# A change to a kernel

A Trainium2 kernel in Tile. Each change is traced through the code before it is run; then its result is given, and at the end why.

## The inputs

From the reference program:

~~~python
D_MODEL = 1024
BATCH = 1
SEQ = 256
DEPTH = 1
SSM_GROUP = 16
SSM_STATE = 64
SSM_WIDTH = D_MODEL // 2
SSM_GROUPS = SSM_WIDTH // SSM_GROUP
HEAD_DIM = 64
N_HEADS = D_MODEL // HEAD_DIM
N_KV = N_HEADS // 4
HPG = N_HEADS // N_KV
ATTN_WIDTH = N_HEADS * HEAD_DIM
KV_WIDTH = N_KV * HEAD_DIM
CMP_BLOCK = 32
CMP_STRIDE = 16
CMP_HIDDEN = 4 * HEAD_DIM
SLC_BLOCK = 64
SLC_TOPK = 16
WINDOW = 512
Q_CHUNK = 64
FORCED_SCORE = 1e4
IN_WIDTH = ATTN_WIDTH + 6 * KV_WIDTH + 3 * N_HEADS + SSM_WIDTH + 2 * D_MODEL
N_GROUPS = 4
EXP_PER_GROUP = 8
N_EXPERTS = N_GROUPS * EXP_PER_GROUP
TOPK_IN_GROUP = 2
D_EXPERT = D_MODEL // 4
MOE_BLOCK = 128
EPS = 1e-6
NEG = -1e30
kernel_name = "hybrid_s5_nsa_hmoe_adaln"
~~~

The reference program's inputs, by name, type and shape:

~~~text
x: float32 [1, 256, 1024]
c: float32 [1, 1024]
ada_w: float32 [1, 1024, 6144]
ada_b: float32 [1, 6144]
norm1_g: float32 [1, 1024]
w_in: float32 [1, 1024, 5168]
ssm_lam_re: float32 [1, 32, 64]
ssm_lam_im: float32 [1, 32, 64]
ssm_log_dt: float32 [1, 32]
ssm_b_re: float32 [1, 32, 64, 16]
ssm_b_im: float32 [1, 32, 64, 16]
ssm_c_re: float32 [1, 32, 16, 64]
ssm_c_im: float32 [1, 32, 16, 64]
ssm_d: float32 [1, 32, 16]
ssm_w_glu: float32 [1, 512, 512]
ssm_w_o: float32 [1, 512, 1024]
nsa_cmp_pos: float32 [1, 2, 32, 64]
nsa_cmp_w1: float32 [1, 2, 2048, 256]
nsa_cmp_w2: float32 [1, 2, 256, 64]
nsa_w_o: float32 [1, 1024, 1024]
w_out: float32 [1, 1024, 1024]
norm2_g: float32 [1, 1024]
moe_w_group: float32 [1, 1024, 4]
moe_b_group: float32 [1, 4]
moe_w_expert: float32 [1, 1024, 32]
moe_b_expert: float32 [1, 32]
moe_w_gate: float32 [1, 32, 1024, 256]
moe_w_up: float32 [1, 32, 1024, 256]
moe_w_down: float32 [1, 32, 256, 1024]
final_g: float32 [1024]
~~~

## The kernel

This version passes the check below. Parts that the changes do not touch are left out, as marked.

~~~python
import math
from contextlib import ExitStack, nullcontext
import concourse.bass as bass
import concourse.tile as tile
from concourse import mybir
from concourse.bass import ds
from concourse._compat import with_exitstack
F32 = mybir.dt.float32
F32R = mybir.dt.float32r
BF16 = mybir.dt.bfloat16
AF = mybir.ActivationFunctionType
ALU = mybir.AluOpType
AX = mybir.AxisListType
PSUM = bass.MemoryType.PSUM
L = 256
D = 1024
EPS = 1e-6
NEG = -1e30
PI = math.pi
MAGIC = 12582912.0
GELU_C = math.sqrt(2.0 / math.pi)
CAP = 64
NE = 32
NW = 4
BLOCKS = [(e, 2, 64) for e in range(0, NW, 2)] + [(e, 4, 32) for e in range(NW, NE, 4)]
GROUPS = [BLOCKS[i:i + 2] for i in range(0, len(BLOCKS), 2)]
NA, NE_, ND, NF, NG = 5, 1, 3, 5, 3
POOL_LO = (("vs", 0), ("vs", 1), ("q1", 0))
_PK = {}
# ... lines 30 to 37 left out
NPK = _n
# ... lines 39 to 41 left out
WIN = ["ks", "kw", "vs", "vw", "q0", "q1", "q2", "q3",
       "ga0", "gs0", "ga1", "gs1", "ga2", "gs2", "ga3", "gs3"]
@with_exitstack
def hybrid(ctx: ExitStack, tc: tile.TileContext, A, out, dbg=None, stop=None):
    nc = tc.nc
    V, S, G, T = nc.vector, nc.scalar, nc.gpsimd, nc.tensor
    if dbg is None:
        def dbg(name, ap):
            return None
    def f32(ap):
        return ap.bitcast(F32)
    cp = ctx.enter_context(tc.tile_pool(name="cp", bufs=1))
    ringA = ctx.enter_context(tc.tile_pool(name="ringA", bufs=NA))
    rings = [ringA]
    turn = [0]
    def set_rings(pools):
        rings[:] = pools
        turn[0] = 0
    def room(name, e, shape, pool=None):
        if pool is None:
            pool = rings[turn[0] % len(rings)]
            turn[0] += 1
        t = pool.tile([128, 2048], F32, name=f"{name}{e}", tag="w")
        n = 1
        for s_ in shape:
            n *= s_
        v = t[:, :n]
        return v.rearrange("p (a b) -> p a b", a=shape[0]) if len(shape) == 2 else v
    def load(src, shape, name, pool=None):
        v = room(name, "", shape, pool)
        nc.sync.dma_start(v, src)
        return v
    prs = ctx.enter_context(ExitStack())
    proj = prs.enter_context(tc.tile_pool(name="proj", bufs=1))
    ssm_stack = ctx.enter_context(ExitStack())
    sp = ssm_stack.enter_context(tc.tile_pool(name="sp", bufs=1, side="right"))
    wps = ctx.enter_context(ExitStack())
    wp = wps.enter_context(tc.tile_pool(name="wp", bufs=1, side="right"))
    prep = ctx.enter_context(ExitStack())
    pp = prep.enter_context(tc.tile_pool(name="pp", bufs=1, side="right"))
    pas, pbs = ctx.enter_context(ExitStack()), ctx.enter_context(ExitStack())
    psa = pas.enter_context(tc.tile_pool(name="psa", bufs=1, space=PSUM, side="right"))
    psb = pbs.enter_context(tc.tile_pool(name="psb", bufs=1, space=PSUM))
    def bank(nm, tag):
        return (psa if tag in ("mm", "o") else psb).tile([128, 512], F32, name=nm, tag=tag, bufs={"mm": 2, "s": 3, "pt": 2, "o": 1}[tag])
    pk = cp.tile([128, NPK1], F32, name="pk")
    x = cp.tile([128, 2, D], F32, name="x")
# ... lines 89 to 92 left out
    pkb = pp.tile([128, 1024], F32, name="pkb")
    win = {}
    def load_win(nm):
        if nm not in win:
            win[nm] = load(A["win"][WIN.index(nm)], [8, 256], f"win_{nm}")
# ... lines 98 to 108 left out
    rb = cp.tile([1, 36], F32, name="rb")
    nc.sync.dma_start(rb, A["rb"])
    def P(name):
        a, b = _PK[name]
        return pk[:, a:b] if b <= NPK1 else pkb[:, a - NPK1:b - NPK1]
    Vc = sp.tile([128, 16, 2, 160], F32, name="Vc")
    V.memset(Vc, 0.0)
    bw = pp.tile([128, 16, 2, 128], F32, name="bw")
    V.memset(bw, 0.0)
    ident = cp.tile([128, 128], F32, name="ident")
    G.memset(ident, 1.0)
    G.affine_select(out=ident, in_=ident, compare_op=ALU.is_equal, fill=0.0, base=0, pattern=[[-1, 128]], channel_multiplier=1)
    identb = cp.tile([128, 128], BF16, name="identb")
    V.tensor_copy(identb, ident)
    I32 = mybir.dt.int32
    itok = pp.tile([128, 128], I32, name="itok", tag="it")
    G.iota(itok, pattern=[[1, 4], [4, 32]], base=0, channel_multiplier=0)
    tk = pp.tile([128, 128], F32, name="tk")
    V.tensor_copy(tk, itok)
    iq = cp.tile([128, 1], I32, name="iq")
    G.iota(iq, pattern=[[0, 1]], base=0, channel_multiplier=4)
    tq = cp.tile([128, 1], F32, name="tq")
# ... lines 131 to 133 left out
    icmp = cp.tile([128, 16], I32, name="icmp")
    G.iota(icmp, pattern=[[16, 16]], base=31, channel_multiplier=0)
    cend = cp.tile([128, 16], F32, name="cend")
    V.tensor_copy(cend, icmp)
    mask0 = cp.tile([128, 272], BF16, name="mask0")
# ... lines 139 to 142 left out
    maskc1 = cp.tile([128, 16], BF16, name="maskc1")
    V.tensor_scalar(cend, cend, -128.0, None, op0=ALU.add)
    V.tensor_scalar(maskc1, cend, tq, NEG, op0=ALU.is_gt, op1=ALU.mult)
    V.memset(maskc1[:, 15:16], NEG)
    rowv = cp.tile([128, 1], F32, name="rowv")
    V.tensor_scalar(rowv, tq, 31.0, None, op0=ALU.is_ge)
    onesb = cp.tile([128, 128], BF16, name="onesb")
    V.memset(onesb, 1.0)
    ltri = cp.tile([128, 128], BF16, name="ltri")
    G.affine_select(out=ltri, in_=onesb, compare_op=ALU.is_gt, fill=0.0, base=0, pattern=[[1, 128]], channel_multiplier=-1)
    it1 = pp.tile([128, 256], I32, name="it1", tag="it")
    G.iota(it1, pattern=[[1, 256]], base=1, channel_multiplier=0)
    itok1 = cp.tile([128, 256], F32, name="itok1")
    V.tensor_copy(itok1, it1)
    desc = cp.tile([128, 8], F32, name="desc")
    V.tensor_scalar(desc, itok1[:, 0:8], -1.0, 9.0, op0=ALU.mult, op1=ALU.add)
    tok1 = cp.tile([128, 2, 2], F32, name="tok1")
    for b in range(2):
        V.tensor_scalar(tok1[:, b], tq.to_broadcast([128, 2]), 128.0 * b + 1.0, None, op0=ALU.add)
    def rsqrt1(o, last, part, pool, nm):
        v_ = pool.tile([128, 1], F32, name=nm + "v")
        h_ = pool.tile([128, 1], F32, name=nm + "h")
        t_ = pool.tile([128, 1], F32, name=nm + "t")
        V.tensor_scalar(v_, last, part, 1.0 / D, op0=ALU.add, op1=ALU.mult)
        V.tensor_scalar(h_, last, part, -0.5 / D, op0=ALU.add, op1=ALU.mult)
        V.tensor_scalar(o.bitcast(I32), v_.bitcast(I32), -0.5, 1597463007.0, op0=ALU.mult, op1=ALU.add)
        for _ in range(3):
            V.scalar_tensor_tensor(t_, o, h_, o, op0=ALU.mult, op1=ALU.mult)
            V.scalar_tensor_tensor(o, t_, 1.5, o, op0=ALU.add, op1=ALU.mult)
    mp = cp
    csb = mp.tile([128, 8, 32], F32, name="csb")
    ct = mp.tile([128, 8], F32, name="ct")
    S.activation(ct, P("c"), AF.Tanh, scale=0.5)
    V.tensor_scalar(ct, ct, 0.5, 0.5, op0=ALU.mult, op1=ALU.add)
    V.tensor_mul(ct, ct, P("c"))
    V.tensor_copy(csb, ct.unsqueeze(2).to_broadcast([128, 8, 32]))
    scr = sp.tile([128, 4480], F32, name="scr")
    xn = scr[:, 0:2048].rearrange("p (b d) -> p b d", b=2)
    xnT = scr[:, 2048:4096].rearrange("p (k t) -> p k t", k=8)
    ss = mp.tile([128, 2], F32, name="ss")
    rstd = mp.tile([128, 2], F32, name="rstd")
# ... lines 184 to 192 left out
    modT = mp.tile([128, 4, 8], F32, name="modT")
    Gm = mp.tile([128, 2, 8], F32, name="Gm")
    def mod_sum(slot, vec, k, tag):
        pm_k = bank(f"pm{vec}{k}", tag)
        for j in range(2):
            for t in range(4):
                T.matmul(pm_k[32 * t:32 * t + 32, 0:256], lhsT=csb[:, 2 * t + j], rhs=slot[:, 2 * t + j], start=j == 0, stop=j == 1, tile_position=(0, 32 * t))
        ms = (pp if vec == 0 else at).tile([128, 256], F32, name=f"msk{vec}{k}", tag=f"msk{vec}", bufs=2 - vec // 2)
        S.copy(ms, pm_k[:, 0:256])
        return pm_k, ms, vec, k
    def mod_end(pm_k, ms, vec, k):
        for v in range(2):
            T.transpose(pm_k[:, 256 + 128 * v:384 + 128 * v], ms[:, 128 * v:128 * v + 128], ident)
        mr = mp.tile([128, 2], F32, name=f"mr{vec}{k}", tag="mr", bufs=2)
        V.tensor_reduce(mr, pm_k[:, 256:512].rearrange("p (v t r) -> p v t r", v=2, t=4)[:, :, :, 0], axis=AX.X, op=ALU.add)
        V.tensor_add(modT[:, vec:vec + 2, k], mr, P("ada_b").rearrange("p (v k) -> p v k", k=8)[:, vec:vec + 2, k])
        V.scalar_tensor_tensor(Gm[:, vec // 2, k:k + 1], modT[:, vec + 1, k:k + 1], 1.0, P("n1g" if vec == 0 else "n2g")[:, k:k + 1], op0=ALU.add, op1=ALU.mult)
    hTh = proj.tile([128, 8, 256], F32R, name="hTh")
    hTl = proj.tile([128, 8, 256], F32R, name="hTl")
    def flat(a_):
        return a_.rearrange("p m t -> p (m t)")
    def split(src, nm, npart=2):
        a, n = src.shape[1], src.shape[2]
        res = []
        st = a // npart
        for i in range(npart):
            s = src[:, i * st:(i + 1) * st]
            hi = proj.tile([128, 1024], F32R, name=f"{nm}h{i}", tag="whi", bufs=2)
            lo = proj.tile([128, 1024], F32R, name=f"{nm}l{i}", tag="wlo", bufs=2)
# ... lines 222 to 226 left out
        return res
    pe_last, mod_due, early, pool_last = [None], [], [True], [None]
    def mm3(o, ah, al, bh, bl, start, stop):
        T.matmul(o, lhsT=ah, rhs=bh, start=start, stop=False)
        T.matmul(o, lhsT=ah, rhs=bl, start=False, stop=False)
        pe_last[0] = T.matmul(o, lhsT=al, rhs=bh, start=False, stop=stop)
    ADA = {"vc": 8, "ks": 9, "kw": 10, "vs": 11, "vw": 12, "ng": 13, "gs1": 14, "gs3": 15,
           "q0": 16, "gs0": 17, "q1": 18, "ga0": 19, "q2": 20, "ga1": 21, "q3": 22, "ga2": 23}
    SUM = {"ga0": 16, "q2": 17, "ga1": 18, "gs2": 19, "ga2": 20, "ga3": 21, "nwo1": 22, "nwo3": 23}
    def tick(nm):
        while mod_due:
            with tc.issue_after(pe_last[0].ins):
                mod_end(*mod_due.pop(0))
        if nm in ADA:
            with tc.issue_after((pool_last if ADA[nm] > 15 else pe_last)[0].ins):
                ada_next(ADA[nm])
        if nm in SUM:
            ada_sum(SUM[nm])
    def mmtile(nm):
        return psa.tile([128, 512], F32, name=nm, tag="mm", bufs=2)
    def proj_T(nm):
        load_win(nm)
        w = split(win[nm], nm)
        o = mmtile(f"pj_{nm}").rearrange("p (m t) -> p m t", m=2)
        for k in range(8):
            for m in range(2):
                c = slice(128 * m, 128 * m + 128)
                mm3(o[:, m], w[k][0][:, c], w[k][1][:, c], hTh[:, k], hTl[:, k], k + m == 0, k + m == 8)
        tick(nm if nm != "q0" else "")
        return o
    def proj_N(nm):
        load_win(nm)
        w = split(win[nm], nm)
        o = mmtile(f"pj_{nm}").rearrange("p (m t) -> p m t", m=2)
        for k in range(8):
            for b in range(2):
                sl = slice(128 * b, 128 * b + 128)
                h_, l_ = hTh[:, k, sl], hTl[:, k, sl]
                mm3(o[:, b], h_, l_, w[k][0], w[k][1], k + b == 0, k + b == 8)
        tick(nm)
        return o
    onesc = cp.tile([128, 128], F32, name="onesc")
    V.memset(onesc, 1.0)
    agr = {}
    def ada_next(sl):
        if sl < 16:
            p_ = mod_sum(load(A["adat"][sl], [8, 256], f"ada_{sl}"), 2, sl - 8, "s")
            if early[0]:
                mod_due.append(p_)
            else:
                mod_end(*p_)
            return
        a_ = agr[sl] = late.tile([128, 256], F32, name=f"agr{sl}", tag="agr", bufs=2)
        for h in range(2):
            w = adt[:, h]
            G.dma_start(w, A["adat"][sl][:, 4 * h:4 * h + 4])
            for t in range(4):
                G.tensor_scalar(w[:, t], w[:, t], ct[:, 4 * h + t:4 * h + t + 1], 1.0, op0=ALU.mult, op1=ALU.mult)
            G.tensor_add(w[:, 0:2], w[:, 0:2], w[:, 2:4])
            if h == 0:
                G.tensor_add(a_, w[:, 0], w[:, 1])
            else:
                G.tensor_add(w[:, 0], w[:, 0], w[:, 1])
                G.tensor_add(a_, a_, w[:, 0])
    def ada_sum(sl):
        with tc.issue_after(pe_last[0].ins):
            g = sl - 16
            pr_ = bank(f"prs{g}", "s")
            g_ = gb[g // 4][:, 256 * (g % 4):256 * (g % 4) + 256]
            T.matmul(pr_[:, 0:256], lhsT=onesc, rhs=agr[sl], start=True, stop=True)
            V.tensor_add(g_, g_, pr_[:, 0:256])
    U = scr[:, 3456:4480].rearrange("p (b g c) -> p b g c", b=2, g=16)
    o4 = [mmtile(f"pj_u{i}").rearrange("p (b n) -> p b n", b=2) for i in range(2)]
    o4 += [bank(f"pj_{nm}", tag).rearrange("p (m t) -> p m t", m=2) for nm, tag in (("kc", "o"), ("vc", "s"))]
    for k in range(8):
        mod_end(*mod_sum(ada1[k], 0, k, "s"))
        hf = pp.tile([128, 256], F32, name=f"hf{k}", tag="hf", bufs=2)
        V.tensor_scalar(hf, xnT[:, k], Gm[:, 0, k:k + 1], modT[:, 0, k:k + 1], op0=ALU.mult, op1=ALU.add)
        S.activation(hTh[:, k], xnT[:, k], AF.Identity, bias=modT[:, 0, k:k + 1], scale=Gm[:, 0, k:k + 1])
        V.tensor_sub(hTl[:, k], hf, f32(hTh[:, k]))
        hi = proj.tile([128, 1024], F32R, name=f"sh{k}", tag="whi", bufs=2)
        lo = proj.tile([128, 1024], F32R, name=f"sl{k}", tag="wlo", bufs=2)
        S.copy(hi, slab[k])
        V.tensor_sub(lo, slab[k], f32(hi))
        for i in range(2):
            for b in range(2):
                sl, c = slice(128 * b, 128 * b + 128), slice(256 * i, 256 * i + 256)
                mm3(o4[i][:, b], hTh[:, k, sl], hTl[:, k, sl], hi[:, c], lo[:, c], k + b == 0, k + b == 8)
        for i in range(2, 4):
            for m in range(2):
# ... lines 317 to 325 left out
    Wt = wp.tile([128, 16, 2, 128], F32, name="Wt")
    Tt = sp.tile([128, 16, 128], F32, name="Tt")
    Vt = Vc[:, :, :, 32:160]
    pows = sp.tile([128, 5, 2, 16], F32, name="pows")
    pwA = sp.tile([128, 8, 2, 16], F32, name="pwA")
    pwB = sp.tile([128, 8, 2, 16], F32, name="pwB")
    aS = sp.tile([128, 3, 2, 2, 16], F32, name="aS")
    def tiny(name):
        return pp.tile([128, 16], F32, name=name)
    dt_ = tiny("dt_")
    lrdt, mag, th, n_, r_, q_, sn, sh_, cs_ = (tiny(n) for n in ("lrdt", "mag", "th", "n_", "r_", "q_", "sn", "sh_", "cs_"))
    ebits = pp.tile([128, 16], mybir.dt.int32, name="ebits")
    def exp_(o, a_):
        V.tensor_scalar(r_, a_, -88.2, 88.2, op0=ALU.max, op1=ALU.min)
        V.tensor_scalar(n_, r_, 1.0 / math.log(2.0), MAGIC, op0=ALU.mult, op1=ALU.add)
        V.tensor_scalar(n_, n_, -MAGIC, None, op0=ALU.add)
        V.scalar_tensor_tensor(r_, n_, -0.693359375, r_, op0=ALU.mult, op1=ALU.add)
        V.scalar_tensor_tensor(r_, n_, 2.12194440e-4, r_, op0=ALU.mult, op1=ALU.add)
        S.activation(q_, r_, AF.Tanh, scale=0.5)
        V.tensor_scalar(ebits, n_, 127.0, 8388608.0, op0=ALU.add, op1=ALU.mult)
        V.tensor_scalar(r_, q_, -1.0, 1.0, op0=ALU.mult, op1=ALU.add)
        V.reciprocal(r_, r_)
        V.scalar_tensor_tensor(r_, q_, 1.0, r_, op0=ALU.add, op1=ALU.mult)
        V.tensor_mul(o, r_, ebits.bitcast(F32))
# ... lines 350 to 360 left out
    V.tensor_scalar(q_, r_, 0.25, None, op0=ALU.mult)
# ... lines 362 to 366 left out
    for a_, b_ in ((1.0 / 120, -1.0 / 720), (-1.0 / 6, 1.0 / 24)):
        V.scalar_tensor_tensor(sn, sn, a_, sh_, op0=ALU.add, op1=ALU.mult)
        V.scalar_tensor_tensor(cs_, cs_, b_, sh_, op0=ALU.add, op1=ALU.mult)
    V.scalar_tensor_tensor(sn, sn, 1.0, q_, op0=ALU.add, op1=ALU.mult)
    V.scalar_tensor_tensor(cs_, cs_, -0.5, sh_, op0=ALU.add, op1=ALU.mult)
    V.tensor_scalar(cs_, cs_, 1.0, None, op0=ALU.add)
    for _ in range(2):
        V.tensor_mul(q_, sn, sn)
        V.scalar_tensor_tensor(sn, sn, 2.0, cs_, op0=ALU.mult, op1=ALU.mult)
# ... lines 376 to 380 left out
    def cmul2(ore, oim, ar, ai, br, bi, t1, t2, t3, t4):
        for e, o_, p_, q_, a_, b_ in ((G, ore, br, bi, t1, t2), (V, oim, bi, br, t3, t4)):
            e.tensor_mul(a_, ar, p_)
            e.tensor_mul(b_, ai, q_)
            (e.tensor_sub if e is G else e.tensor_add)(o_, a_, b_)
    def cmul(eng, ore, oim, ar, ai, br, bi, t1, t2):
        eng.tensor_mul(t1, ar, br)
        eng.tensor_mul(t2, ai, bi)
        eng.tensor_sub(ore, t1, t2)
        eng.tensor_mul(t1, ar, bi)
        eng.tensor_mul(t2, ai, br)
        eng.tensor_add(oim, t1, t2)
# ... lines 393 to 409 left out
    def bc(a):
        return a.unsqueeze(2).to_broadcast([128, 16, 16])
    def h3(a):
        return a.rearrange("p (g h) -> p g h", g=16)
    B0 = pp.tile([128, 16, 2, 32], F32, name="B0")
    G.memset(B0, 0.0)
    bcur = [[pp.tile([128, 16, 16], F32, name=f"b{r}{i}") for r in range(2)] for i in range(2)]
    gw = pp.tile([128, 2, 16, 16], F32, name="gw")
# ... lines 418 to 442 left out
    pk4 = pp.tile([128, 9, 2, 16], F32, name="pk4")
# ... lines 444 to 453 left out
    for i_ in range(3):
        if i_:
            sq, sq_ = pp.tile([128, 2, 16], F32, name=f"sq{i_}"), sq
# ... lines 457 to 461 left out
    sct = sp.tile([128, 2, 16, 8], F32, name="sct")
    sct2 = sp.tile([128, 2, 16, 8], F32, name="sct2")
    R = sp.tile([128, 3, 16, 9], F32, name="R")
# ... lines 465 to 487 left out
    skip = pp.tile([32, 16, 32], F32, name="skip")
    G.tensor_mul(skip, ident[0:32, 0:32].unsqueeze(1).to_broadcast([32, 16, 32]), P("dskip")[0:32].unsqueeze(2).to_broadcast([32, 16, 32]))
    G.memset(Tt, 0.0)
    pst = bank("pst2", "pt").rearrange("p (a b) -> p a b", a=4)
    for gi in range(4):
        for r in range(3):
            for q in range(4):
# ... lines 495 to 497 left out
                else:
                    T.matmul(pst[32 * q:32 * q + 32, gi, 0:32], lhsT=ident[0:32, 0:32], rhs=skip[:, gp], start=False, stop=True, tile_position=(0, 32 * q))
    cws = [load(A["cw1"][n], [8, 256], f"cw1_{n}") for n in range(2)]
    prep.close()
    adar = ctx.enter_context(tc.tile_pool(name="adar", bufs=1))
    adt = adar.tile([128, 2048], F32, name="adt", tag="w").rearrange("p (h t n) -> p h t n", h=2, t=4)
    ringE = ctx.enter_context(tc.tile_pool(name="ringE", bufs=NE_))
    set_rings([ringE] + [ringA] * 5)
# ... lines 506 to 513 left out
    def sc8(a):
        return a.unsqueeze(3).to_broadcast([128, 2, 16, 8])
    sctv = [sp.tile([128, 2, 16, 8], F32, name=f"sctv{i}") for i in range(2)]
    def scan():
        for k in range(1, 8):
            for gh in range(2):
                e, sa, sb, g_ = (G, sct, sct2, slice(0, 10)) if gh == 0 else (V, *sctv, slice(10, 16))
                sa, sb = sa[:, :, g_], sb[:, :, g_]
                if g_.start == g_.stop:
                    continue
                e.tensor_mul(sa, sc8(pwA[:, 1])[:, :, g_], Ls[:, k, 0:2, g_])
                e.tensor_mul(sb, sc8(pwB[:, 1])[:, :, g_], Ls[:, k, 1:3, g_])
                e.tensor_add(sa, sa, sb)
                e.tensor_add(Ls[:, k + 1, 0:2, g_], Ls[:, k + 1, 0:2, g_], sa)
                if k < 7:
                    e.tensor_copy(Ls[:, k + 1, 2, g_], Ls[:, k + 1, 0, g_])
        V.memset(R[:, :, :, 0], 0.0)
        V.tensor_copy(R[:, 0:2, :, 1:8], Ls[:, 8, 0:2, :, 0:7])
# ... lines 532 to 549 left out
    at = ap_.enter_context(tc.tile_pool(name="at", bufs=1))
    cmps = ctx.enter_context(ExitStack())
    cz = cmps.enter_context(tc.tile_pool(name="cz", bufs=1, side="right"))
    KV2 = cz.tile([128, 2, 4, 128], F32, name="KV2")
    for i, nm in enumerate(("kc", "vc")):
# ... lines 555 to 568 left out
    with tc.issue_after(kv_last.ins):
        for q in range(4):
            for jp in range(4):
                S.copy(Tt4[32 * jp:32 * jp + 32, q, :, 32 * jp:128], pst[32 * q:32 * q + 32, :, 0:128 - 32 * jp])
    def gelu2(o, ps_, tmp, tmp2, scale=None):
        S.activation(tmp, ps_, AF.Square)
        V.tensor_scalar(tmp, tmp, 0.044715, 1.0, op0=ALU.mult, op1=ALU.add)
        V.tensor_mul(tmp, tmp, ps_)
        S.activation(tmp2, tmp, AF.Tanh, scale=GELU_C)
        V.scalar_tensor_tensor(o, tmp2, 1.0, ps_, op0=ALU.add, op1=ALU.mult)
    KS = at.tile([128, 4, 528], F32R, name="KS")
    KL = at.tile([128, 4, 528], F32R, name="KL")
    for gp in range(2):
        G.memset(f32(KL[64 - 64 * gp:128 - 64 * gp].rearrange("p (m two) t -> p m two t", two=2)[:, :, gp]), 0.0)
    def keys(nm, offs):
        o = proj_T(nm)
        for gp in range(2):
            own = slice(64 * gp, 64 * gp + 64)
            for b in range(2):
                src = o[own, :, 128 * b:128 * b + 128]
                for hv in range(2):
                    hs = slice(64 * hv, 64 * hv + 64)
                    dst = KS[hs].rearrange("p (m two) t -> p m two t", two=2)[:, :, gp, offs[b]:offs[b] + 128]
                    (S.copy if hv == gp else V.tensor_copy)(dst, src)
                V.tensor_sub(KL[own].rearrange("p (m two) t -> p m two t", two=2)[:, :, gp, offs[b]:offs[b] + 128], src,
                             f32(KS[own].rearrange("p (m two) t -> p m two t", two=2)[:, :, gp, offs[b]:offs[b] + 128]))
    keys("ks", (128, 0))
    pc = psb.tile([128, 512], F32, name="pc", tag="pt", bufs=2)
    for n in range(4):
        if n > 1:
            cws.append(load(A["cw1"][n], [8, 256], f"cw1_{n}"))
        cw = cws[n]
        tick(f"cw{n}")
        blk = cz.tile([128, 2, 4, 4, 16], F32, name=f"blk{n}", tag="blk", bufs=2)
        G.memset(blk[:, :, :, :, 15:16].rearrange("p k c g o -> p k c (g o)"), 0.0)
        for kd in range(2):
            k8 = KV2[:, kd].rearrange("p g (m e) -> p e g m", e=8)
            V.tensor_tensor(blk[:, kd, :, :, 0:15], k8[:, 4 * (n % 2):4 * (n % 2) + 4, :, n // 2:n // 2 + 15],
                            P("pos")[:, 16 * kd + 4 * n:16 * kd + 4 * n + 4].unsqueeze(2).unsqueeze(3).to_broadcast([128, 4, 4, 15]), op=ALU.add)
        for c in range(4):
            for kd in range(2):
                T.matmul(pc[64 * kd:64 * kd + 64, 0:256], lhsT=blk[:, kd, c].rearrange("p g n -> p (g n)"), rhs=cw[:, 4 * kd + c],
                         start=n + c == 0, stop=n + c == 6, tile_position=(0, 64 * kd))
    ch = cz.tile([128, 256], F32, name="ch")
    ca = cz.tile([128, 256], F32, name="ca")
    cb = cz.tile([128, 256], F32, name="cb")
    gelu2(ch, pc[:, 0:256], ca, cb)
    pch = psb.tile([128, 512], F32, name="pch", tag="pt", bufs=2)
    for m in range(2):
        T.transpose(pch[:, 128 * m:128 * m + 128], ch[:, 128 * m:128 * m + 128], ident)
    hid = cz.tile([128, 2, 128], F32, name="hid")
    S.activation(hid, pch[:, 0:256], AF.Copy, scale=0.5)
    pkc = psb.tile([128, 512], F32, name="pkc", tag="pt", bufs=2)
    w2k = P("w2k").rearrange("p (m d) -> p m d", m=2)
# ... lines 623 to 631 left out
    vcn = at.tile([64, 64], F32, name="vcn")
    S.copy(vcn, pkc[0:64, 64:128])
    vcz = at.tile([64, 2, 4, 64], F32, name="vcz")
    bm = at.tile([64, 4], F32, name="bm")
    V.tensor_reduce(bm, ident[0:64, 0:64].rearrange("p (h n) -> p h n", n=16), axis=AX.X, op=ALU.add)
    rep = at.tile([64, 2, 2, 2, 16], F32, name="rep")
    for g2_ in range(2):
        for ii in range(2):
            V.tensor_copy(rep[:, g2_, ii].rearrange("p g n -> p (g n)"), ident[0:64, 32 * g2_:32 * g2_ + 32])
    pvr = psb.tile([128, 512], F32, name="pvr", tag="pt", bufs=2)
    for g2_ in range(2):
# ... lines 643 to 650 left out
    vv = at.tile([128, 2, 2, 256], F32, name="vv")
    for i, nm in enumerate(("vs", "vw")):
# ... lines 653 to 660 left out
    ogs = at.tile([48, 256], F32, name="ogs")
# ... lines 662 to 664 left out
    gt = at.tile([128, 2, 48], F32, name="gt")
    V.tensor_copy(gt, og[:, 256:384].rearrange("p (b c) -> p b c", b=2)[:, :, 0:48])
    V.tensor_scalar(gt, gt, 0.5, 0.5, op0=ALU.mult, op1=ALU.add)
    dbg("gt", gt)
    dbg("KS", f32(KS))
    stp = ap_.enter_context(tc.tile_pool(name="stp", bufs=1))
    sys_ = ctx.enter_context(ExitStack())
    sy = sys_.enter_context(tc.tile_pool(name="sy", bufs=1, side="right"))
    yTh = stp.tile([128, 4, 256], F32R, name="yTh")
    yTl = stp.tile([128, 4, 256], F32R, name="yTl")
    y_last = [None]
    def outputs(o, hb, tl):
        for jj in range(4):
            for m in range(3):
                for q in range(4):
                    gp = 8 * hb + 4 * tl + q
                    dst = o[32 * q:32 * q + 32, tl].rearrange("p (b j c) -> p j b c", b=2, j=4)[:, jj]
                    if m == 0:
                        lw, rw = Tt[:, gp, 32 * jj:32 * jj + 32], U[:, :, gp]
                    else:
                        lw, rw = Vt[:, gp, m - 1, 32 * jj:32 * jj + 32], Ls[:, 0:8, m - 1, gp].rearrange("p k s -> p s k")
                    y_last[0] = T.matmul(dst, lhsT=lw, rhs=rw, start=m == 0, stop=m == 2, tile_position=(0, 32 * q))
    for hb in range(2):
        o = bank(f"y{hb}", "s").rearrange("p (m t) -> p m t", m=2)
        for tl in range(2):
            outputs(o, hb, tl)
        of = o.rearrange("p m t -> p (m t)")
        ya = sy.tile([128, 512], F32, name=f"ya{hb}", tag="ya")
        yb = sy.tile([128, 512], F32, name=f"yb{hb}", tag="yb")
        gelu2(ya, of, ya, yb)
        S.activation(flat(yTh[:, 2 * hb:2 * hb + 2]), ya, AF.Copy, scale=0.5)
        V.scalar_tensor_tensor(flat(yTl[:, 2 * hb:2 * hb + 2]), ya, 0.5, f32(flat(yTh[:, 2 * hb:2 * hb + 2])), op0=ALU.mult, op1=ALU.subtract)
    with tc.issue_after(y_last[0].ins):
        q0 = proj_T("q0")
    early[0] = False
    sys_.close()
    ssm_stack.close()
    gbp = ctx.enter_context(tc.tile_pool(name="gbp", bufs=1, side="right"))
    gb = [gbp.tile([128, 1024], F32, name=f"gb{i}") for i in range(2)]
    for i, vec in enumerate((2, 5)):
        nc.sync.dma_start(gb[i], A["ada_b"][:, 1024 * vec:1024 * vec + 1024].to_broadcast([128, 1024]))
    lats = ctx.enter_context(ExitStack())
    late = lats.enter_context(tc.tile_pool(name="late", bufs=1, side="right"))
    oTh = late.tile([128, 8, 256], F32R, name="oTh")
    oTl = late.tile([128, 8, 256], F32R, name="oTl")
    ats = ctx.enter_context(ExitStack())
    aw = ats.enter_context(tc.tile_pool(name="aw", bufs=1, side="right"))
    def glu():
        wg_ = load(A["glu"], [4, 512], "glu")
        zs = []
        for mh in range(2):
            wg = split(wg_[:, :, 256 * mh:256 * mh + 256], f"glu{mh}", 1)
            zs.append(mmtile(f"z{mh}").rearrange("p (m t) -> p m t", m=2))
            for k in range(4):
                for m in range(2):
                    c = slice(128 * m, 128 * m + 128)
                    mm3(zs[mh][:, m], wg[k][0][:, c], wg[k][1][:, c], yTh[:, k], yTl[:, k], k + m == 0, k + m == 4)
        for mh in range(2):
            h_, l_ = flat(yTh[:, 2 * mh:2 * mh + 2]), flat(yTl[:, 2 * mh:2 * mh + 2])
            za = aw.tile([128, 768], F32, name=f"za{mh}", tag="pr", bufs=2)[:, 0:512]
            zb = aw.tile([128, 768], F32, name=f"zb{mh}", tag="pr", bufs=2)[:, 0:512]
# ... lines 726 to 731 left out
    def gate(nm):
        o = proj_T(nm)
        tg[nm] = late.tile([128, 512], F32, name=f"t_{nm}")
        S.activation(tg[nm], flat(o), AF.Tanh, scale=0.5)
    def ssm_out(n):
        gate(f"gs{n}")
        t = tg[f"gs{n}"]
        w = split(load(A["wso"][n], [4, 256], f"wso{n}"), f"wso{n}", 1)
        o = mmtile(f"p2_{n}").rearrange("p (m t) -> p m t", m=2)
        for k in range(4):
            for m in range(2):
                c = slice(128 * m, 128 * m + 128)
                mm3(o[:, m], w[k][0][:, c], w[k][1][:, c], yTh[:, k], yTl[:, k], k + m == 0, k + m == 4)
        V.scalar_tensor_tensor(t, t, 1.0, flat(o), op0=ALU.add, op1=ALU.mult)
    FILL = ((lambda: ssm_out(0),), (lambda: gate("ga0"), lambda: ssm_out(1)), (lambda: gate("ga1"), lambda: ssm_out(2)),
            (lambda: gate("ga2"), lambda: gate("ga3"), lambda: ssm_out(3)))
    for qc in range(4):
        G2_, ip = qc // 2, qc % 2
        o = proj_T(f"q{qc}") if qc else q0
        QS = aw.tile([128, 2, 2, 256], F32R, name=f"QS{qc}", tag="QS", bufs=2)
# ... lines 752 to 758 left out
        SC = aw.tile([128, 2, 4, 16], F32, name=f"SC{qc}", tag="SC", bufs=2)
        po = psa.tile([128, 2, 256], F32, name=f"po{qc}", tag="o", bufs=1)
        pTs = [None, None]
        for ii in range(2):
            for gp in range(2):
# ... lines 764 to 767 left out
                s0 = psb.tile([128, 512], F32, name=f"s0{nm}", tag="s", bufs=3)
                s1 = psb.tile([128, 512], F32, name=f"s1{nm}", tag="s", bufs=3)
                s2 = psb.tile([128, 512], F32, name=f"s2{nm}", tag="s", bufs=3)
                def score(s_, t0, c0, n, masks):
                    T.matmul(s_[:, 0:n], lhsT=QS[:, ii, gp, t0:t0 + 128], rhs=KS[:, g, c0:c0 + n], start=True, stop=False)
                    T.matmul(s_[:, 0:n], lhsT=QS[:, ii, gp, t0:t0 + 128], rhs=KL[:, g, c0:c0 + n], start=False, stop=False)
                    for z, (a_, b_, m_) in enumerate(masks):
                        T.matmul(s_[:, a_:b_], lhsT=identb, rhs=m_, start=False, stop=z == len(masks) - 1)
# ... lines 776 to 778 left out
                st = aw.tile([128, 4, 4], F32, name=f"st{nm}", tag="st", bufs=4)
# ... lines 780 to 785 left out
                pr = aw.tile([128, 768], F32, name=f"pr{nm}", tag="pr", bufs=2)
# ... lines 787 to 794 left out
                pta = psb.tile([128, 512], F32, name=f"pta{nm}", tag="pt", bufs=2)
                ptb = psb.tile([128, 512], F32, name=f"ptb{nm}", tag="pt", bufs=2)
# ... lines 797 to 800 left out
                pT = aw.tile([128, 768], F32, name=f"pT{nm}", tag="pT", bufs=2)
# ... lines 802 to 810 left out
        cst = aw.tile([128, 2, 4], F32, name=f"cst{qc}", tag="cst", bufs=2)
        cst2 = aw.tile([128, 2, 4], F32, name=f"cst2{qc}", tag="cst2", bufs=2)
        V.tensor_reduce(cst, SC, axis=AX.X, op=ALU.max)
        V.tensor_tensor(SC, SC, cst.unsqueeze(3).to_broadcast([128, 2, 4, 16]), op=ALU.subtract)
        S.activation(SC, SC, AF.Exp, scale=0.125)
        V.tensor_reduce(cst, SC, axis=AX.X, op=ALU.add)
# ... lines 817 to 821 left out
        V.tensor_tensor(SC, SC, cst2.unsqueeze(3).to_broadcast([128, 2, 4, 16]), op=ALU.mult)
        ptc = psb.tile([128, 512], F32, name=f"ptc{qc}", tag="pt", bufs=2)
        for b in range(2):
            T.transpose(ptc[0:64, 128 * b:128 * b + 128], SC[:, b].rearrange("p h n -> p (h n)"), ident)
        pTc = aw.tile([64, 256], F32, name=f"pTc{qc}", tag="pTc", bufs=2)
# ... lines 827 to 841 left out
    ringD = ctx.enter_context(tc.tile_pool(name="ringD", bufs=ND))
# ... lines 843 to 845 left out
    mg = mgs.enter_context(tc.tile_pool(name="mg", bufs=1))
    perm = mg.tile([128, 128], F32, name="perm")
    V.tensor_scalar(perm, itok1[:, 0:128], tq, 1.0, op0=ALU.subtract, op1=ALU.is_equal)
    G2, sh2 = Gm[:, 1], modT[:, 2]
    g1b, g2b = gb
    wr = P("wr").rearrange("p (k e) -> p k e", k=8)
    wrs = mp.tile([128, 8, 36], F32, name="wrs")
    V.tensor_tensor(wrs, wr, G2.unsqueeze(2).to_broadcast([128, 8, 36]), op=ALU.mult)
    mgh = mg.tile([128, 8, 256], F32R, name="mgh")
    mgl = mg.tile([128, 8, 256], F32R, name="mgl")
    for m4 in range(4):
        ta, ts_ = tg[f"ga{m4}"], tg[f"gs{m4}"]
        w1s = split(nwo[m4], f"nwo{m4}")
        o1 = psb.tile([128, 2, 256], F32, name=f"p1_{m4}", tag="s", bufs=3)
# ... lines 860 to 864 left out
        V.scalar_tensor_tensor(ta, ta, 1.0, flat(o1), op0=ALU.add, op1=ALU.mult)
# ... lines 866 to 869 left out
    prb = psa.tile([128, 512], F32, name="prb", tag="mm", bufs=2)
    for k in range(8):
        T.matmul(prb[0:1, 0:36], lhsT=sh2[:, k:k + 1], rhs=wr[:, k], start=k == 0, stop=k == 7)
    V.tensor_add(rb, rb, prb[0:1, 0:36])
    T.matmul(prb[:, 0:36], lhsT=onesc[0:1], rhs=rb, start=True, stop=True)
    rbias = mp.tile([128, 36], F32, name="rbias")
    S.copy(rbias, prb[:, 0:36])
    lats.close()
    ringF = ctx.enter_context(tc.tile_pool(name="ringF", bufs=NF, side="right"))
    pbs.close()
    pm_ = ctx.enter_context(tc.tile_pool(name="pm_", bufs=1, space=PSUM))
    ss2 = mp.tile([128, 2, 4], F32, name="ss2")
    plg = psa.tile([128, 2, 36], F32, name="plg", tag="o", bufs=1)
    px_due, pl_due = [], []
    def x2_T(n, b, xT):
        px = pm_.tile([128, 2, 128], F32, name=f"px{n}{b}", tag=f"acc{n % 2}{b}")
        for m in range(2):
            T.transpose(px[:, m], x[:, b, 256 * n + 128 * m:256 * n + 128 * m + 128], ident)
        S.copy(xT[:, :, 128 * b:128 * b + 128], px)
        pl_due.append((n, b, xT))
    def x2_logits(n, b, xT):
        for m in range(2):
            pe_last[0] = T.matmul(plg[:, b], lhsT=xT[:, m, 128 * b:128 * b + 128], rhs=wrs[:, 2 * n + m], start=n + m + b == 0, stop=n + m + b == 5)
    for n in range(4):
        wo = split(wout[n], f"wout{n}")
        cs = slice(256 * n, 256 * n + 256)
        tmp = mg.tile([128, 2, 256], F32, name=f"x2t{n}", tag="x2t", bufs=1)
        xT = mg.tile([128, 2, 256], F32, name=f"xT{n}", tag="xT", bufs=2)
# ... lines 898 to 914 left out
    acc = [[pm_.tile([128, 512], F32, name=f"acc{b}{h}", tag=f"acc{b}{h}") for h in range(2)] for b in range(2)]
# ... lines 916 to 923 left out
    rp = rq.enter_context(tc.tile_pool(name="rp", bufs=1, side="right"))
    mo = cp
    low8 = wr.rearrange("p k e -> p (k e)")[:, 0:64].rearrange("p (i j) -> p i j", i=8)
    V.tensor_tensor(low8, desc.unsqueeze(1).to_broadcast([128, 8, 8]), desc.unsqueeze(2).to_broadcast([128, 8, 8]), op=ALU.is_gt)
    rstd2 = rp.tile([128, 2], F32, name="rstd2")
    part = rp.tile([128, 2], F32, name="part")
# ... lines 930 to 934 left out
    lg = rp.tile([128, 2, 36], F32, name="lg")
# ... lines 936 to 938 left out
    pmr = ctx.enter_context(tc.tile_pool(name="pmr", bufs=1, space=PSUM, side="right"))
# ... lines 940 to 948 left out
    def rt_(name, shape):
        return rp.tile([128, 2] + shape, F32, name=name)
    def bc3(a_, n):
        return a_.unsqueeze(2).to_broadcast([128, 2, n])
    def rank(vals, n, nm):
        cmp_ = csb.rearrange("p a b -> p (a b)")[:, 0:4 * n * n].rearrange("p (b i z j) -> p b i z j", b=2, i=n, z=2)
        r_ = rt_("rank" + nm, [n])
        one, oth = vals.unsqueeze(3).to_broadcast([128, 2, n, n]), vals.unsqueeze(2).to_broadcast([128, 2, n, n])
        V.tensor_tensor(cmp_[:, :, :, 1], one, oth, op=ALU.is_equal)
        V.tensor_tensor(cmp_[:, :, :, 0], one, oth, op=ALU.is_lt)
        V.tensor_tensor(cmp_[:, :, :, 1], cmp_[:, :, :, 1], low8[:, 0:n, 0:n].unsqueeze(1).to_broadcast([128, 2, n, n]), op=ALU.mult)
        V.tensor_reduce(r_, cmp_.rearrange("p b i z j -> p b i (z j)"), axis=AX.X, op=ALU.add)
        return r_
    gl = lg[:, :, 0:4]
    grank, goh, em, el = rank(gl, 4, "g"), rt_("goh", [4]), rt_("em", [4, 8]), rt_("el", [8])
    V.tensor_scalar(goh, grank, 0.5, None, op0=ALU.is_lt)
# ... lines 965 to 968 left out
    V.tensor_scalar(sel, erank, 1.5, None, op0=ALU.is_lt)
    rw = mo.tile([128, 2, 2, 32], F32, name="rw")
    rk1, wsel = rw[:, 0], rw[:, 1]
    mselb = rp.tile([128, 2, 32], BF16, name="mselb")
    for m_ in (mselb, msel):
        V.tensor_tensor(m_.rearrange("p b (g e) -> p b g e", g=4), sel.unsqueeze(2).to_broadcast([128, 2, 4, 8]), gob, op=ALU.mult)
    prk = pmr.tile([128, 512], F32, name="prk", tag="dn1")[:, 0:96].rearrange("p (a e) -> p a e", a=3)
# ... lines 976 to 982 left out
    yh, ot, yl, O2 = (proj.tile([128, 1024], F32R, name=f"room{i_}", tag=("whi", "wlo")[i_ // 2], bufs=2).rearrange("p (h d) -> p h d", h=2) for i_ in range(4))
# ... lines 984 to 987 left out
    def masks(gi):
        e0, _, s_ = GROUPS[gi][0]
        n = sum(n_e for _, n_e, _ in GROUPS[gi])
        O4 = O2[:, gi % 2, 0:2 * n * s_].rearrange("p (b e s) -> p b e s", b=2, e=n)
        for b in range(2):
            dve_last[0] = V.tensor_tensor(O4[:, b], rk1[:, b, e0:e0 + n].unsqueeze(2).to_broadcast([128, n, s_]), itok1[:, CAP - s_:CAP].unsqueeze(1).to_broadcast([128, n, s_]), op=ALU.is_equal)
        return O4.rearrange("p b e s -> p b (e s)")
    own = mo.tile([128, 3, 8], F32, name="own")
# ... lines 996 to 1000 left out
    mgs.close()
    mx = ctx.enter_context(ExitStack())
    mw = mx.enter_context(tc.tile_pool(name="mw", bufs=2))
    t2 = pk[:, 0:512].rearrange("p (h d) -> p h d", h=2)
    ringG = mx.enter_context(tc.tile_pool(name="ringG", bufs=NG))
    rest = rings[turn[0] % 6:] + rings[:turn[0] % 6]
    set_rings([adar] + rest[:4] + [ringD] + [ringF] * NF + [ringD] * 2 + rest[4:] + [ringG] * NG)
    def gather(O, S_, nm):
        xe = []
        for kp in range(4):
            pg = pmr.tile([128, 2, 256], F32, name=f"pg{nm}{kp}", tag="pg")
            xk = xe4[:, 2 * kp:2 * kp + 2]
            for ki in range(2):
                k = 2 * kp + ki
                for b in range(2):
                    for i, h in enumerate((hh_, hl_)):
                        T.matmul(pg[:, ki, 0:S_], lhsT=h[:, b, 128 * k:128 * k + 128], rhs=O[:, b], start=b + i == 0, stop=b + i == 2)
            for ki in range(2):
                k = 2 * kp + ki
                if ki:
                    S.activation(xk[:, ki, 0:S_], pg[:, ki, 0:S_], AF.Identity, bias=sh2[:, k:k + 1], scale=G2[:, k:k + 1])
                else:
                    dve_last[0] = V.tensor_scalar(xk[:, ki, 0:S_], pg[:, ki, 0:S_], G2[:, k:k + 1], sh2[:, k:k + 1], op0=ALU.mult, op1=ALU.add)
            xe += [xk[:, 0], xk[:, 1]]
            if kp == 1:
                dve_half[0] = dve_last[0]
        return xe
    def slots(M, O, mts, nm):
        pmeta = pmr.tile([128, 512], F32, name=f"pmeta{nm}", tag="pg")
        res = []
        for i, (mt, mine) in enumerate(mts):
# ... lines 1032 to 1034 left out
            ws = mw.tile([128, 2], F32, name=f"ws{nm}{i}", tag="ws", bufs=4)
            wt = mw.tile([128, 8], F32, name=f"wt{nm}{i}", tag="wt")
# ... lines 1037 to 1041 left out
    def ffn_block(n_e, s_, xe, ws, wgu, wdn, nm, last):
        M = s_ * n_e
        gu = pmr.tile([128, 512], F32, name=f"gu{nm}", tag="gu")
# ... lines 1045 to 1051 left out
        OT = OT2[:, count[0] % 2]
# ... lines 1053 to 1058 left out
        pa_ = pmr.tile([128, 512], F32, name=f"pa{nm}", tag="dn1")[:, 0:256].rearrange("p (c t) -> p c t", c=2)
        for c in range(2):
            T.transpose(pa_[:, c, 0:M], t[0:M, 128 * c:128 * c + 128], ident[0:M, 0:M])
        ac = mw.tile([128, 2, 128], F32, name=f"ac{nm}", tag="ac")
        S.activation(ac[:, :, 0:M], pa_[:, :, 0:M], AF.Copy, scale=0.5)
        for h in range(2):
            dn = (pmr if h else pm_).tile([128, 512], F32, name=f"dn{nm}{h}", tag=f"dn{h}")
# ... lines 1066 to 1075 left out
        def sums():
            for h in range(2):
                for b in range(2):
                    sl = slice(128 * b, 128 * b + 128)
                    T.matmul(acc[b][h], lhsT=OT[0:M, sl], rhs=yh[0:M, h], start=False, stop=False)
                for b in range(2):
                    sl = slice(128 * b, 128 * b + 128)
                    T.matmul(acc[b][h], lhsT=OT[0:M, sl], rhs=yl[0:M, h], start=False, stop=last)
# ... lines 1084 to 1087 left out
    def weights():
        gm, gtmp, gsum, m1, m2 = rt_("gm", []), rt_("gtmp", [4]), rt_("gsum", []), rt_("m1", []), rt_("m2", [])
        o1, o2, etmp = rt_("o1", [8]), rt_("o2", [8]), rt_("etmp", [8])
        V.tensor_reduce(gm, gl, axis=AX.X, op=ALU.max)
        V.tensor_tensor(gtmp, gl, bc3(gm, 4), op=ALU.subtract)
        S.activation(gtmp, gtmp, AF.Exp)
        V.tensor_scalar(o1, erank, 0.5, None, op0=ALU.is_lt)
        V.tensor_sub(o2, sel, o1)
        V.tensor_reduce(m1, el, axis=AX.X, op=ALU.max)
        V.tensor_tensor(etmp, o2, el, op=ALU.mult)
        V.tensor_reduce(m2, etmp, axis=AX.X, op=ALU.add)
        V.tensor_sub(m2, m2, m1)
        S.activation(m2, m2, AF.Exp)
        V.tensor_reduce(gsum, gtmp, axis=AX.X, op=ALU.add)
        V.reciprocal(gsum, gsum)
        V.tensor_scalar(m1, m2, 1.0, None, op0=ALU.add)
# ... lines 1104 to 1106 left out
        V.tensor_tensor(o1, o1, bc3(m1, 8), op=ALU.mult)
        V.tensor_tensor(o2, o2, bc3(m2, 8), op=ALU.mult)
        V.tensor_add(o1, o1, o2)
        V.tensor_tensor(wsel.rearrange("p b (g e) -> p b g e", g=4), o1.unsqueeze(2).to_broadcast([128, 2, 4, 8]), gob, op=ALU.mult)
        meta = mo.tile([128, 2, 8, 10], F32R, name="meta")
# ... lines 1112 to 1119 left out
        cnt = mo.tile([128, 32], I32, name="cnt")
        last_ = rp.tile([128, 32], F32, name="last_")
# ... lines 1122 to 1124 left out
        cmx = mo.tile([128, 1], I32, name="cmx")
        V.tensor_reduce(cmx, last_, axis=AX.X, op=ALU.max)
# ... lines 1127 to 1156 left out
    ss3 = mo.tile([128, 2, 2], F32, name="ss3")
    rstd3 = mo.tile([128, 2], F32, name="rstd3")
    part3 = mo.tile([128, 2], F32, name="part3")
    def squares():
        for h in range(2):
            for b in range(2):
                S.activation(ty2[:, b], acc[b][h], AF.Square, accum_out=ss3[:, b, h:h + 1])
            if h == 0:
                V.tensor_scalar(part3, ss3[:, :, 0], D * EPS, None, op0=ALU.add)
# ... lines 1166 to 1168 left out
    with tc.If(cmax > CAP):
        with tc.For_i(0, NE) as e:
            ce = nc.values_load(cnt[0:1, ds(e, 1)], min_val=0, max_val=256 + CAP - 32)
            for blk_ in range(1, 256 // CAP + 1):
                with tc.If(ce > CAP * blk_):
# ... lines 1174 to 1176 left out
                    rc = mw.tile([128, 2, 2, 1], F32, name=f"rc{nm}", tag="rc")
                    V.tensor_copy(rc, rw[:, :, :, ds(e, 1)])
                    V.tensor_scalar(rc[:, 0], rc[:, 0], -float(CAP * blk_), None, op0=ALU.add)
                    gm_ = mw.tile([128, 2, 10], F32R, name=f"gm{nm}", tag="gm")
# ... lines 1181 to 1184 left out
                    O = O2[:, 0, 0:128].rearrange("p (b s) -> p b s", b=2)
# ... lines 1186 to 1197 left out
        c, a_ = slice(c0, c0 + n), acc[b][c0 // 512][:, c0 % 512:c0 % 512 + n]
# ... lines 1199 to 1205 left out
def _lay(i):
    import numpy as np
    def kp(a):
        return a.reshape(-1, 128).T
# ... lines 1210 to 1220 left out
    pk["dskip"] = np.tile(i["ssm_d"][0].reshape(16, 32).T, (4, 1))
# ... lines 1222 to 1231 left out
    for n, nm in enumerate(("kc", "vc", "ks", "vs", "kw", "vw")):
# ... lines 1233 to 1258 left out
def kernel(**inputs):
# ... lines 1260 to 1265 left out
    arrays, A = {}, {}
    for name, a in _lay({n: _np.asarray(v) for n, v in inputs.items()}).items():
        arrays[f"in_{name}_dram"] = a
        A[name] = nc.dram_tensor(f"in_{name}_dram", a.shape, _mybir.dt.from_np(a.dtype), kind="ExternalInput").ap()
    out = nc.dram_tensor("out_0_dram", (1, L, D), F32, kind="ExternalOutput").ap()
# ... lines 1271 to 1275 left out
~~~

## The check

Each version is built for the chip and then run in the instruction-level simulator with its race detector on. The run must end, and the outputs must be finite and agree with the reference within bounds. A version can fail by a data race, a semaphore race, a deadlock, NaN or inf, wrong values, a read of memory that it has not written, or a refusal by the build. The simulator fills memory that was never written with NaN and refuses most reads of bytes that still belong to an earlier tile. Tile gives a tile its slot at its first write; tiles of one tag take their slots in the order in which the code first writes them, while other ready work may be reordered; a deadlock over slots is found when the kernel is built. The race detector takes semaphore waits and drains, with what follows from them, as order. Queue order serves between TensorE's matmuls and transposes, except in the row-tile case below; on another engine it does not order a compute instruction's write after an earlier compute instruction's read, whatever the distance. It also counts as data races, when nothing orders them, two engines on one PSUM bank and 32-partition quadrant, reads included; two matmuls from different row tiles of one tiling mode into one bank and quadrant; and two Pool instructions in which different Q7 cores both read or both write the same 16 partitions, the cores being counted from each operand's start partition. A wait on an engine's compute instruction covers its earlier compute instructions. Most reads of SBUF or PSUM bytes last written under another tensor's name are refused, padding included.

## Change 1, to the kernel above

~~~diff
--- before.py
+++ after.py
@@ -230,18 +230,15 @@
         T.matmul(o, lhsT=ah, rhs=bh, start=start, stop=False)
         T.matmul(o, lhsT=ah, rhs=bl, start=False, stop=False)
         pe_last[0] = T.matmul(o, lhsT=al, rhs=bh, start=False, stop=stop)
-    ADA = {"vc": 8, "ks": 9, "kw": 10, "vs": 11, "vw": 12, "ng": 13, "gs1": 14, "gs3": 15,
-           "q0": 16, "gs0": 17, "q1": 18, "ga0": 19, "q2": 20, "ga1": 21, "q3": 22, "ga2": 23}
-    SUM = {"ga0": 16, "q2": 17, "ga1": 18, "gs2": 19, "ga2": 20, "ga3": 21, "nwo1": 22, "nwo3": 23}
+    ADA = {"vc": (8,), "ks": (9, 16), "kw": (10, 17), "vs": (11, 18), "vw": (12, 19), "ng": (13, 20), "q0": (21,), "gs0": (22,), "q1": (23,),
+           "gs1": (14,), "gs3": (15,)}
     def tick(nm):
         while mod_due:
             with tc.issue_after(pe_last[0].ins):
                 mod_end(*mod_due.pop(0))
-        if nm in ADA:
-            with tc.issue_after((pool_last if ADA[nm] > 15 else pe_last)[0].ins):
-                ada_next(ADA[nm])
-        if nm in SUM:
-            ada_sum(SUM[nm])
+        for sl in ADA.get(nm, ()):
+            with tc.issue_after(pe_last[0].ins):
+                (ada_gate if sl > 15 else ada_next)(sl)
     def mmtile(nm):
         return psa.tile([128, 512], F32, name=nm, tag="mm", bufs=2)
     def proj_T(nm):
@@ -265,36 +262,22 @@
                 mm3(o[:, b], h_, l_, w[k][0], w[k][1], k + b == 0, k + b == 8)
         tick(nm)
         return o
-    onesc = cp.tile([128, 128], F32, name="onesc")
-    V.memset(onesc, 1.0)
-    agr = {}
+    quart = cp.tile([128, 128], F32, name="quart")
+    V.memset(quart, 0.0)
+    for t in range(4):
+        V.memset(quart[32 * t:32 * t + 1], 1.0)
     def ada_next(sl):
-        if sl < 16:
-            p_ = mod_sum(load(A["adat"][sl], [8, 256], f"ada_{sl}"), 2, sl - 8, "s")
-            if early[0]:
-                mod_due.append(p_)
-            else:
-                mod_end(*p_)
-            return
-        a_ = agr[sl] = late.tile([128, 256], F32, name=f"agr{sl}", tag="agr", bufs=2)
-        for h in range(2):
-            w = adt[:, h]
-            G.dma_start(w, A["adat"][sl][:, 4 * h:4 * h + 4])
-            for t in range(4):
-                G.tensor_scalar(w[:, t], w[:, t], ct[:, 4 * h + t:4 * h + t + 1], 1.0, op0=ALU.mult, op1=ALU.mult)
-            G.tensor_add(w[:, 0:2], w[:, 0:2], w[:, 2:4])
-            if h == 0:
-                G.tensor_add(a_, w[:, 0], w[:, 1])
-            else:
-                G.tensor_add(w[:, 0], w[:, 0], w[:, 1])
-                G.tensor_add(a_, a_, w[:, 0])
-    def ada_sum(sl):
-        with tc.issue_after(pe_last[0].ins):
-            g = sl - 16
-            pr_ = bank(f"prs{g}", "s")
-            g_ = gb[g // 4][:, 256 * (g % 4):256 * (g % 4) + 256]
-            T.matmul(pr_[:, 0:256], lhsT=onesc, rhs=agr[sl], start=True, stop=True)
-            V.tensor_add(g_, g_, pr_[:, 0:256])
+        p_ = mod_sum(load(A["adat"][sl], [8, 256], f"ada_{sl}"), 2, sl - 8, "s")
+        if early[0]:
+            mod_due.append(p_)
+        else:
+            mod_end(*p_)
+    def ada_gate(sl):
+        g = sl - 16
+        pm_g, ms, _, _ = mod_sum(load(A["adat"][sl], [8, 256], f"ada_{sl}"), 2, sl - 8, "s")
+        g_ = gb[g // 4][:, 256 * (g % 4):256 * (g % 4) + 256]
+        pe_last[0] = T.matmul(pm_g[:, 256:512], lhsT=quart, rhs=ms, start=True, stop=True)
+        V.tensor_add(g_, g_, pm_g[:, 256:512])
     U = scr[:, 3456:4480].rearrange("p (b g c) -> p b g c", b=2, g=16)
     o4 = [mmtile(f"pj_u{i}").rearrange("p (b n) -> p b n", b=2) for i in range(2)]
     o4 += [bank(f"pj_{nm}", tag).rearrange("p (m t) -> p m t", m=2) for nm, tag in (("kc", "o"), ("vc", "s"))]
@@ -500,9 +483,12 @@
     cws = [load(A["cw1"][n], [8, 256], f"cw1_{n}") for n in range(2)]
     prep.close()
     adar = ctx.enter_context(tc.tile_pool(name="adar", bufs=1))
-    adt = adar.tile([128, 2048], F32, name="adt", tag="w").rearrange("p (h t n) -> p h t n", h=2, t=4)
     ringE = ctx.enter_context(tc.tile_pool(name="ringE", bufs=NE_))
-    set_rings([ringE] + [ringA] * 5)
+    set_rings([adar, ringE] + [ringA] * 5)
+    gbp = ctx.enter_context(tc.tile_pool(name="gbp", bufs=1))
+    gb = [gbp.tile([128, 1024], F32, name=f"gb{i}") for i in range(2)]
+    for i, vec in enumerate((2, 5)):
+        nc.sync.dma_start(gb[i], A["ada_b"][:, 1024 * vec:1024 * vec + 1024].to_broadcast([128, 1024]))
     dbg("Wt", Wt)
     dbg("Tt", Tt)
     dbg("Vt", Vt)
@@ -609,13 +595,12 @@
             for kd in range(2):
                 T.matmul(pc[64 * kd:64 * kd + 64, 0:256], lhsT=blk[:, kd, c].rearrange("p g n -> p (g n)"), rhs=cw[:, 4 * kd + c],
                          start=n + c == 0, stop=n + c == 6, tile_position=(0, 64 * kd))
-    ch = cz.tile([128, 256], F32, name="ch")
     ca = cz.tile([128, 256], F32, name="ca")
     cb = cz.tile([128, 256], F32, name="cb")
-    gelu2(ch, pc[:, 0:256], ca, cb)
+    gelu2(ca, pc[:, 0:256], ca, cb)
     pch = psb.tile([128, 512], F32, name="pch", tag="pt", bufs=2)
     for m in range(2):
-        T.transpose(pch[:, 128 * m:128 * m + 128], ch[:, 128 * m:128 * m + 128], ident)
+        T.transpose(pch[:, 128 * m:128 * m + 128], ca[:, 128 * m:128 * m + 128], ident)
     hid = cz.tile([128, 2, 128], F32, name="hid")
     S.activation(hid, pch[:, 0:256], AF.Copy, scale=0.5)
     pkc = psb.tile([128, 512], F32, name="pkc", tag="pt", bufs=2)
@@ -699,10 +684,6 @@
     early[0] = False
     sys_.close()
     ssm_stack.close()
-    gbp = ctx.enter_context(tc.tile_pool(name="gbp", bufs=1, side="right"))
-    gb = [gbp.tile([128, 1024], F32, name=f"gb{i}") for i in range(2)]
-    for i, vec in enumerate((2, 5)):
-        nc.sync.dma_start(gb[i], A["ada_b"][:, 1024 * vec:1024 * vec + 1024].to_broadcast([128, 1024]))
     lats = ctx.enter_context(ExitStack())
     late = lats.enter_context(tc.tile_pool(name="late", bufs=1, side="right"))
     oTh = late.tile([128, 8, 256], F32R, name="oTh")
@@ -871,7 +852,7 @@
     for k in range(8):
         T.matmul(prb[0:1, 0:36], lhsT=sh2[:, k:k + 1], rhs=wr[:, k], start=k == 0, stop=k == 7)
     V.tensor_add(rb, rb, prb[0:1, 0:36])
-    T.matmul(prb[:, 0:36], lhsT=onesc[0:1], rhs=rb, start=True, stop=True)
+    T.matmul(prb[:, 0:36], lhsT=quart[0:1], rhs=rb, start=True, stop=True)
     rbias = mp.tile([128, 36], F32, name="rbias")
     S.copy(rbias, prb[:, 0:36])
     lats.close()
@@ -1003,8 +984,8 @@
     mw = mx.enter_context(tc.tile_pool(name="mw", bufs=2))
     t2 = pk[:, 0:512].rearrange("p (h d) -> p h d", h=2)
     ringG = mx.enter_context(tc.tile_pool(name="ringG", bufs=NG))
-    rest = rings[turn[0] % 6:] + rings[:turn[0] % 6]
-    set_rings([adar] + rest[:4] + [ringD] + [ringF] * NF + [ringD] * 2 + rest[4:] + [ringG] * NG)
+    rest = rings[turn[0] % 7:] + rings[:turn[0] % 7]
+    set_rings(rest[:5] + [ringD] + [ringF] * NF + [ringD] * 2 + rest[5:] + [ringG] * NG)
     def gather(O, S_, nm):
         xe = []
         for kp in range(4):
~~~

### Trace

1. The diff in order.
 - ADA becomes a map to tuples: "ks" carries (9, 16), "kw" (10, 17), "vs" (11, 18), "vw" (12, 19), "ng" (13, 20), "q0" (21,), "gs0" (22,), "q1" (23,). SUM goes. `tick` loops over the tuple, each slice under `issue_after(pe_last[0].ins)`.
 - `onesc` becomes `quart` in cp, same [128, 128] size, rows 0, 32, 64, 96 set to one.
 - The Pool path (agr, adt, G.dma_start, G adds) goes. `ada_gate` is added: mod_sum on a ring slot (tag "w"), a PSUM bank of tag "s", an SBUF tile of tag "msk2", a matmul into columns 256:512, an add into gb.
 - adt goes; adar joins the ring rotation; gbp opens earlier, on the left side, with its two DMAs.
 - `ch` goes; gelu2 writes `ca`.
 - gbp's old place goes.
 - `onesc[0:1]` becomes `quart[0:1]`.
 - The rotation becomes modulo 7, and the later ring list changes.

2. Arithmetic of the gate sum. mod_sum writes `pm_k[32 * t:32 * t + 32, 0:256]` from `csb[:, 2 * t + j]` and `slot[:, 2 * t + j]`. For t = 0 it takes k-slices 0 and 1, for t = 3 slices 6 and 7, and each quadrant's 32 rows are equal because csb is a broadcast of ct. quart has ones at rows 0, 32, 64, 96, so `lhsT=quart, rhs=ms` gives, in every output row, the sum of the four quarter sums. The removed code summed `w[:, t]` times `ct[:, 4 * h + t]` over all eight slices and then over partitions. The results agree up to rounding.

3. quart elsewhere. `quart[0:1]` is row 0, set to 1.0 by the t = 0 memset, so the broadcast of rb keeps its ones. The memsets start at partitions 0, 32, 64, 96 on one engine over an earlier memset; Tile orders that overlap.

4. PSUM in ada_gate. The new matmul has start=True on a bank whose first half is already finished. The Trainium skill's PSUM page says that `first_mm` clears bits over the bank and not data, and nothing accumulates into 0:256 afterwards. `S.copy(ms, pm_k[:, 0:256])` reads the same bank, but the matmul reads ms and so waits for that copy. The add reads 256:512 after the matmul. VectorE takes one PSUM input and one SBUF input, which is legal.

5. Slots of tag "msk2". The tile line is `(pp if vec == 0 else at).tile([128, 256], ..., tag=f"msk{vec}", bufs=2 - vec // 2)`. Both ada_next and ada_gate pass vec = 2, so bufs = 2 - 1 = 1. One slot serves slices 8 to 23. Which reads release it? For ada_gate it is the quart matmul, issued at once. For ada_next while `early[0]` is True it is the two transposes in mod_end, which are deferred through `mod_due.append(p_)`. Does a second tile of the tag come between?

6. First trips.
 - At "vc" the tuple is (8,): ms20 is written and its entry is queued in mod_due.
 - At "ks", proj_T's mm3 calls set pe_last to the last ks matmul. tick("ks") pops entry 8 with mod_end behind that matmul. ms20 is read by its transposes and released. This is harmless.
 - Then slice 9: mod_sum writes ms21 into the only slot and mod_due holds entry 9.
 - Then slice 16: ada_gate calls mod_sum. Its eight matmuls fill bank pm28. Its `S.copy(ms, ...)` is the first write of ms28, of the same tag, and needs the slot that ms21 holds. ms21 is released only after its last accessors, the transposes of entry 9, which have not been traced yet.
 - By itself this is not yet a cycle: those transposes could be scheduled ahead of the copy if nothing ties them down.

7. What ties them down? ada_gate ends with `pe_last[0] = T.matmul(pm_g[:, 256:512], lhsT=quart, rhs=ms, ...)`. After tick("ks") pe_last is therefore gate 16's matmul. keys("ks") goes on with copies and subtractions only, and no mm3. Next come `pc = psb.tile(...)` and, at n = 0, `tick(f"cw{n}")`. That is tick("cw0"): `while mod_due: with tc.issue_after(pe_last[0].ins): mod_end(*mod_due.pop(0))`. mod_due holds entry 9 and pe_last is the quart matmul of gate 16. The two transposes of ms21, on the same engine, get an edge behind that matmul.

8. The resulting chain:
 - The transposes of ms21 come after the quart matmul of slice 16 (issue_after).
 - The quart matmul reads ms28, so it comes after S.copy into ms28.
 - S.copy into ms28 needs the single msk2 slot, so it comes after the release of ms21.
 - The release of ms21 comes after the transposes of ms21.
 This closes on itself. Could ms28 take the slot first? No: tiles of one tag are first written in code order, ms21 before ms28. Could the edge be absent? Only if pe_last were reset between the gate and tick("cw0"). keys is printed whole, and so are the lines up to the tick; none of them sets it. `early[0]` becomes False only after q0, so the deferral is active here. All of mod_sum, mod_end, tick and ada_gate is printed.

9. In the old code only slices 8 to 15 wrote msk2 tiles, one per tick, and each entry was drained at a following tick before the next mod_sum, with pe_last always an mm3 matmul. That is why one slot was enough there. The later pairs at kw, vs, vw and ng also put a gate's copy behind a deferred tile; what comes between those ticks is partly left out, and the verdict does not need it.

10. Remaining places.
 - gelu2 with o = tmp = ca: the last op writes ca from cb and pc, and ca was last read by the Tanh activation, so the value is right.
 - adat slices 16 to 23 have the same eight-slice shape as 8 to 15, used with the same load.
 - gb is first written by the DMAs before the first add, so it is never unwritten when read.
 - csb is overwritten only in rank, after all gates.
 - gbp adds 8 KiB on the left while sp is open, and the left-out lines prevent a total; adt's room is kept by adar for ring use.
 - The ring now has seven entries, and the modulo is changed to 7 with it.

11. Weighing. The slot cycle holds on every schedule, because each of its edges comes from a printed line and one-slot allocation. It would be met while the kernel is scheduled, before any data moves. A space refusal is possible but unsupported by the printed lines. The values would otherwise be right. The forecast is a deadlock over the msk2 slot, found at the build.

Verdict before the run: it deadlocks (chance of passing: 4 in 100).

### Result

The version deadlocked.

~~~text
DeadlockException: Deadlock detected!
Tile wng_1754 (needed by I-1755, InstDMACopy from kernel.py::72) is waiting for a slot of tag 'w' of pool 'ringE' (bufs=1); all of that tag's slots are held by ada_17_1538.
Tile msk28_1226 (needed by I-1227, InstTensorCopy from kernel.py::201) is waiting for a slot of tag 'msk2' of pool 'at' (bufs=1); all of that tag's slots are held by msk21_1213.
Tile pm29_1540 (needed by I-1541, InstMatmult from kernel.py::199) is waiting for a slot of tag 's' of pool 'psb' (bufs=3); all of that tag's slots are held by pm21_1204, pm22_1527, pm28_1217.
Tile win_gs0_2423 (needed by I-2424, InstDMACopy from kernel.py::72) is waiting for a slot of tag 'w' of pool 'adar' (bufs=1); all of that tag's slots are held by ada_19_1738.
Tile win_q0_2046 (needed by I-2047, InstDMACopy from kernel.py::72) is waiting for a slot of tag 'w' of pool 'ringA' (bufs=5); all of that tag's slots are held by ada_11_1631, ada_12_1725, ada_13_1791, ada_18_1644, ada_20_1804.
If the tiles on a line above must be live at the same time, raise bufs= for their tag or give some of them another tag.
  line 1252, in kernel: with _tile.TileContext(nc, schedule_with_timeline_sim=True) as tc:
~~~

## Trying a fix

Steps 5 to 8 found it: `msk28_1226` waits in pool `at`, bufs=1, on `msk21_1213`, slices 16 and 9. Line two is this cycle; the other lines follow from it. The repair must put each gate ahead of its paired deferred slice, in all five tuples.

~~~diff
--- before.py
+++ after.py
@@ -231,5 +231,5 @@
         T.matmul(o, lhsT=ah, rhs=bl, start=False, stop=False)
         pe_last[0] = T.matmul(o, lhsT=al, rhs=bh, start=False, stop=stop)
-    ADA = {"vc": (8,), "ks": (9, 16), "kw": (10, 17), "vs": (11, 18), "vw": (12, 19), "ng": (13, 20), "q0": (21,), "gs0": (22,), "q1": (23,),
+    ADA = {"vc": (8,), "ks": (16, 9), "kw": (17, 10), "vs": (18, 11), "vw": (19, 12), "ng": (20, 13), "q0": (21,), "gs0": (22,), "q1": (23,),
            "gs1": (14,), "gs3": (15,)}
     def tick(nm):
~~~

Each tick drains `mod_due` first, so the gate's copy waits only for transposes already traced. Its quart matmul then releases the slot to the deferred slice, whose transposes may safely follow that matmul. No tile is added. Chance of passing: 82 in 100.

The patched version passed the check.

The run confirms that the swapped tuples remove the deadlock and that no fault behind it stops the check; the patched version was not run on a chip. It cures the fault, adds no slot or tile, and gives up only the order within a tick. "must put each gate ahead" is too strong: a separate tag for the gate's tile also breaks the cycle. No run tested the later four pairs alone.

## Why change 1 failed

The rule comes from the code and the check's text: one slot, with first writes in code order, so reads that release it may not be issued behind an instruction that needs the next tile. Before the change, Pool made the gates' per-partition sums in tiles of tag `agr`, and the transposes of each `msk2` tile were traced before the next tile of that tag was written.

On a chip. The build stops while the instructions are being ordered, so no program exists and nothing reaches a chip.

The trace in hindsight. Steps 5 to 8 decided it, and the message bears out their slot wait. The issue_after edge in step 7 stays a reading of the printed code, since the message names only slots. Step 10 left open the space taken by the earlier `gbp`, and step 11 a possible refusal for space. The patched version keeps the same allocations and passed, so that doubt is settled. Step 9 left the ticks between the later pairs to partly left-out lines and did not rest on them. The swapped tuples cover those pairs too.

To carry over. When a second user of a one-slot tag joins a helper whose first user defers its reads, check that the deferred reads are not issued behind an instruction that needs the second tile.
